# A change to a kernel

A Trainium2 kernel in raw Bass. Each change is traced through the code before it is run; then its result is given, and at the end why.

## The inputs

From the reference program:

~~~python
D_MODEL = 1024
BATCH = 1
SEQ = 256
DEPTH = 2
GRID_W = 64
CTX_LEN = 256
HEAD_DIM = 64
ROPE_THETA = 10000.0
Q_BLOCK = 128
EPS = 1e-6
B_WIDTH = D_MODEL // 4
B_GROUPS = 4
B_GROUP_DIM = B_WIDTH // B_GROUPS
POOL_WINDOWS = (2, 4, 8, 16)
A_WIDTH = D_MODEL - B_WIDTH
A_Q_HEADS = A_WIDTH // HEAD_DIM
A_KV_HEADS = A_Q_HEADS // 3
A_GROUP = A_Q_HEADS // A_KV_HEADS
A_KV_WIDTH = A_KV_HEADS * HEAD_DIM
A_IN_WIDTH = A_WIDTH + 2 * A_KV_WIDTH + B_WIDTH
D_CH = D_MODEL // 4
C_QK_DIM = HEAD_DIM
C_V_DIM = 2 * HEAD_DIM
C_WIDTH = D_MODEL - D_CH
C_HEADS = C_WIDTH // C_V_DIM
CONV_WIDTH = 31
C_IN_WIDTH = 3 * C_WIDTH + 2 * D_CH
FFN_HIDDEN = -(-8 * D_MODEL // (3 * 256)) * 256
ALPHA = (2.0 * DEPTH) ** 0.25
BETA = (8.0 * DEPTH) ** -0.25
F32 = jnp.float32
N_MEM = 256
N_MIXERS = 2
D_MIX = D_MODEL
ML_HEADS = 4
ML_HEAD_DIM = 192
ML_WIDTH = ML_HEADS * ML_HEAD_DIM
ML_CHUNK = 64
RG_WIDTH = 768
RG_BLOCKS = 8
RG_BLOCK_DIM = RG_WIDTH // RG_BLOCKS
RG_CONV = 4
RG_C = 8.0
def setup_inputs(seed=0):
    out = dict(first_inputs(seed))
    for name, value in second_inputs(seed + 1).items():
        if name != "x":
            out[name + "_2"] = value
    return out
def setup_inputs(seed=0):
    import zlib
    import numpy as np
    out = dict(_drawn_inputs(seed))
    spreads = {}
    factors = {'ab_q_gain': 8.0,
     'ab_k_gain': 8.0,
     'ab_pool_scale': 8.0,
     'cd_lambda_q1': 4.581,
     'cd_lambda_k1': 8.0,
     'cd_lambda_q2': 8.0,
     'cd_lambda_k2': 8.0,
     'cd_subln_gain': 8.0,
     'cd_conv_b': 8.0,
     'cd_conv_ln_g': 8.0,
     'cd_conv_ln_b': 8.0,
     'ada_b': 4.349,
     'mlstm_norm_g_2': 8.0,
     'rglru_conv_b_2': 7.358,
     'rglru_b_a_2': 22.698,
     'rglru_b_x_2': 8.0,
     'ln1_b_2': 3.363,
     'peer_w_q_2': 7.512,
     'peer_subkeys_2': 7.503,
     'peer_u_2': 8.0,
     'peer_v_2': 7.542,
     'ln2_b_2': 3.558}
    for name, (base, spread) in spreads.items():
        noise = np.random.default_rng([zlib.crc32(name.encode()), seed]).standard_normal(out[name].shape)
        drawn = base * np.exp(spread * noise) if base else spread * noise
        out[name] = __import__('jax').numpy.asarray(drawn.astype(out[name].dtype))
    for name, factor in factors.items():
        out[name] = (out[name] * factor).astype(out[name].dtype)
    return out
~~~

## The kernel

This version passes the check below. Parts that the changes do not touch are left out, as marked.

~~~python
import math
from contextlib import ExitStack
import numpy as np
import concourse.bass as bass
from concourse import mybir
ALU = mybir.AluOpType
ACT = mybir.ActivationFunctionType
F32 = mybir.dt.float32
F32R = mybir.dt.float32r
BF16 = mybir.dt.bfloat16
U32 = mybir.dt.uint32
AX_X = mybir.AxisListType.X
P = 128
D = 1024
T = 256
KD = D // P
DEPTH = 2
HD = 64
FFN = 2816
FH = FFN // P
ALPHA = (2.0 * DEPTH) ** 0.25
# ... lines 22 to 28 left out
RB = 96
NRB = 8
RG_C = 8.0
MH = 4
MDH = 192
PH = 8
# ... lines 35 to 38 left out
R = 6
SPLIT = 3
QUARTER = D // 4
PHASES = 3
CTX, LAT = 0, 1
Q_ORDER = [0, 3, 1, 4, 2, 5, 6, 9, 7, 10, 8, 11]
def const_layout():
# ... lines 46 to 52 stand in the diff
def param_layout():
    at, off = {}, 0
# ... lines 55 to 79 left out
def stages_of(engine, before):
    n = 0
    for name, engines in STAGES:
        if name == before:
            return n
        n += engine in engines
    raise KeyError(before)
# ... lines 87 to 108 left out
READ, WRITE = 12, 16
# ... lines 110 to 115 left out
        for _ in range(ADA_AFTER[l][n]):
# ... lines 117 to 122 left out
        for _ in range(n):
# ... lines 124 to 152 left out
def first_block(stage):
    total = 0
    for name, tensor, n, *_ in WEIGHTS:
        if name == stage:
            return total
        total += blocks_of(tensor, n)
    raise KeyError(stage)
def blocks_in(stage):
    return sum(blocks_of(tensor, n) for name, tensor, n, *_ in WEIGHTS if name == stage)
# ... lines 162 to 167 left out
def split_before(stage):
    total = 0
    for name, tensor, n, *_ in WEIGHTS:
        if name == stage:
            return total
        if name.startswith("out"):
            total += n - (tensor != "rg_out_r")
        total += 0 if n else weight_blocks(tensor) - (len(PLAIN) if tensor.startswith("peer") else 0)
    raise KeyError(stage)
class Chain:
    def __init__(self, eng, sem):
        self.eng, self.sem, self.n = eng, sem, 0
# ... lines 180 to 186 left out
    def steps(self, eng, n, unit, step, phases=2):
# ... lines 188 to 195 left out
        base = self.at
# ... lines 197 to 209 left out
def program(nc, a, out, spread_rows):
    ctx = ExitStack()
    with ctx:
        def sb(name, shape, dt=F32):
            return ctx.enter_context(nc.sbuf_tensor(name, shape, dt))
        def sem(name):
            return ctx.enter_context(nc.semaphore(name))
        C_AT, C_N = const_layout()
        Q_AT, Q_N = param_layout()
        ring = sb("ring", [P, R, D])
# ... lines 220 to 222 left out
        res = sb("res", [P, KD, T])
# ... lines 224 to 228 left out
        cols = sb("cols", [P, 128])
        neg_lam = sb("neg_lam", [P, 1])
        eps_col = sb("eps_col", [P, 2])
        arena = sb("arena", [P, 24064])
        w_split = sb("w_split", [P, SPLIT, 2, D], F32R)
        x_split = sb("x_split", [P, 2, KD, T], F32R)
        h_split = sb("h_split", [P, PHASES, 2, T], F32R)
        ps = ctx.enter_context(nc.psum_tensor("ps", [P, 8, 512], F32))
        wide = ps[:, 0:4, :].rearrange("p b (c n) -> p (b c) n", c=2)
        pair = ps[:, 4:6, :]
        single = ps[:, 6:8, :]
        def const(name, rows=P, lo_row=0):
            lo, hi = C_AT[name]
            return consts[lo_row:lo_row + rows, lo:hi]
        def param(name, i=0, rows=P, n=1):
            lo = Q_AT[name][0] + i
            return params[0:rows, lo:lo + n]
        def part(off, *dims):
            v = arena[:, off:off + int(np.prod(dims))]
            if len(dims) == 2:
                v = v.rearrange("p (a b) -> p a b", a=dims[0])
            elif len(dims) == 3:
                v = v.rearrange("p (a b c) -> p a b c", a=dims[0], b=dims[1])
            return v
# ... lines 253 to 261 left out
        later_kv = consts[:, C_AT["cos"][0]:C_AT["inv_count"][1]].rearrange("p (j t) -> p j t", j=4)
# ... lines 263 to 266 left out
        conv_in = part(12288, 2, T + 2 * CPAD)
        ada_row = part(WORK + 5120, 2 * QUARTER)
# ... lines 269 to 275 stand in the diff
        REST = AHEAD * T
        chosen = res[:, 0:3, :]
        four = res[:, 4:8, :]
# ... lines 279 to 313 left out
        stage = {e: sem(f"{n}_stages") for e, n in (("p", "tensor"), ("a", "scalar"), ("v", "vector"), ("g", "gpsimd"))}
        loaded = sem("loaded")
        filled = [sem(f"slot{i}_filled") for i in range(R)]
        block_used = sem("block_used")
        later_kept = sem("later_memory_kept")
# ... lines 319 to 329 left out
        res_ready, ln_mean, ln_centred, ln_squared, ln_var, ln_scaled, ln_x, x_high = (sem(n) for n in (
            "res_ready", "ln_mean", "ln_centred", "ln_squared", "ln_var", "ln_scaled", "ln_x", "x_high"))
        w_high, w_low = sem("weights_high"), sem("weights_low")
        tile_high, tile_low = sem("tile_high"), sem("tile_low")
        x_low, ln_later, mod_ready = sem("x_low"), sem("ln_later"), sem("mod_ready")
# ... lines 335 to 342 left out
        mn_v, mn_p, mn_a = sem("mnorm_v"), sem("mnorm_p"), sem("mnorm_a")
# ... lines 344 to 356 left out
        coef_made, coef_high, coef_ready, gelu_made = (sem(n) for n in (
# ... lines 358 to 363 stand in the diff
            if beside(l, n):
# ... lines 365 to 371 left out
            return ps[:, ada_bank(l, n), QUARTER:QUARTER + 2 * KD]
# ... lines 373 to 378 stand in the diff
                if n:
                    eng.wait_ge(stage[e], n)
# ... lines 381 to 417 left out
        def out_tiles(l, n):
            lo = n * T if l == 0 else 0
            if l < 3:
                return [(mixed[:, k, lo:lo + T], P) for k in range(KD)]
            return [(mixed[:, k, 0:T], P) for k in (8, 9)] + [(mixed[0:RB, k, 0:T], RB) for k in range(NRB)]
# ... lines 423 to 430 left out
        def _(sp):
# ... lines 432 to 444 left out
                def one(i, par, b):
                    for j in range(unit):
                        fetch(w_in, (i + 2) * unit + j, b[j])
                    fetch(w_out, i, b[unit])
# ... lines 449 to 455 left out
            def stream_peer(l):
# ... lines 457 to 473 left out
                for b in range(2):
                    sp.wait_ge(g_stored[b], 8 * (T // WRITE) * (l + 1))
# ... lines 476 to 480 left out
            for _, name, n, *lo in WEIGHTS:
                if n:
                    stream(a[name], n, lo[0] if lo else 0)
                elif name.startswith("ffn"):
# ... lines 485 to 490 stand in the diff
            g_ = nc.gpsimd
            def pool_windows():
                enter(pool, "attend0")
# ... lines 494 to 521 left out
            def choose(l):
# ... lines 523 to 547 left out
                pool.drain().then_inc(stage["g"], 1)
            for l in (2, 3):
# ... lines 550 to 553 left out
                if l == 2:
                    pool.dma_start(res[:, :, :], a["mem"]).then_inc(mem_loaded, 16)
                pool.dma_start(subk[:, :, :], a[f"subk{l - 2}"]).then_inc(subk_loaded, 16)
# ... lines 557 to 566 stand in the diff
            n_out = [0, 0]
            n_unit, n_ln, n_hid, n_mean, n_back, n_split, n_tile = [0], [0], [0], [0], [0], [0], [0]
            mm = nc.tensor.matmul
            def leave():
                pe.drain().then_inc(stage["p"], 1)
            def wait_filled(blk):
                slot, turn, _, _ = blk
                pe.wait_ge(filled[slot], (turn + 1) * 16)
            def ada_block(l, n, k, blk):
# ... lines 576 to 580 left out
                last.then_inc(block_used, 1)
# ... lines 582 to 588 left out
            def ada(l):
# ... lines 590 to 601 left out
                def one(n, par, b):
                    for k in range(KD):
                        wait_filled(b[k])
                        for q in range(4):
                            last = mm(ps[32 * q:32 * (q + 1), par, 0:QUARTER], cond_wide[:, k, :],
                                      ring[:, b[k][0], q * QUARTER:(q + 1) * QUARTER], start=(k == 0), stop=(k == KD - 1))
                        last.then_inc(block_used, 1)
                    if n:
                        turn(n - 1)
                place.steps(pe, 2, KD, one)
                turn(1)
# ... lines 613 to 618 stand in the diff
                        wait_filled(b[0])
# ... lines 620 to 624 left out
                        w = ring[:, b[0][0], 0:KD * width].rearrange("p (k c) -> p k c", k=KD)
# ... lines 626 to 632 stand in the diff
                            for t in range(nt // P):
# ... lines 634 to 637 left out
                        last.then_inc(block_used, 1)
# ... lines 639 to 722 left out
            def attend(l):
# ... lines 724 to 786 left out
                if l == 2:
# ... lines 788 to 793 left out
                    pe.wait_ge(mn_v, 1)
# ... lines 795 to 804 left out
                    later(1)
# ... lines 806 to 811 stand in the diff
                scores(0)
                scores(1)
                for i in range(n):
# ... lines 815 to 822 left out
                            place.steps(pe, 1, 1, lambda _, par, b: (wait_filled(b[0]), ada_block(m // (6 * KD), m // KD % 6, m % KD, b[0])))
# ... lines 824 to 829 stand in the diff
                    if piece is not None:
# ... lines 831 to 836 stand in the diff
                        last = mm(wide[:, m, :], ring[0:rows, blk[0], m * P:(m + 1) * P], rhs,
                                  start=(m % 2 == 0), stop=False, skip_group_check=True)
                    else:
                        for p, (wp, rp) in enumerate(((0, 0), (0, 1), (1, 0))):
                            last = mm(wide[:, m, :], w_split[0:rows, blk[3], wp, m * P:(m + 1) * P],
                                      h_split[0:rows, i % PHASES, rp, :], start=False, stop=(final and p == 2),
                                      skip_group_check=True)
# ... lines 844 to 851 left out
            def out_project(name, tiles, lo=0, hi=None):
                hi = len(tiles) if hi is None else hi
                if lo == 0 and name != f"out0{LAT}":
                    enter(pe, name)
                base = split_before(name)
                def one(i, par, b):
                    rhs, rows = tiles[i]
                    if i == 0:
                        wait_filled(b[0])
                    else:
                        pe.wait_ge(w_low, base + i)
                        pe.wait_ge(tile_low, n_tile[0] + i)
                    last = accumulate(i, rhs, b[0], rows, i == len(tiles) - 1)
                    last.then_inc(block_used, 1)
                for i in range(lo, hi):
                    place.steps(pe, 1, 1, lambda _, par, b: one(i, par, b))
# ... lines 868 to 873 stand in the diff
                    last = mm(pair[:, 0, 0:T], const("mean_d"), res[:, k, :], start=(k == 0), stop=(k == KD - 1))
                last.then_inc(ln_mean, 1)
                if between:
                    between()
                for k in range(KD):
                    pe.wait_ge(ln_squared, 4 * n_ln[0] + k // 2 + 1)
                    last = mm(pair[:, 1, 0:T], const("mean_d"), work[:, k * T:(k + 1) * T],
# ... lines 881 to 892 stand in the diff
                            last.then_inc(bank_ready, 1)
                last.then_inc(block_used, 1)
            def split_ready(k):
                pe.wait_ge(x_low, KD * n_split[0] + k + 1)
            def hidden(name, n, unit, between=None):
                base, w_base = n_hid[0], split_before(name) - first_block(name)
                def go_in_first(blks):
                    for k in range(KD):
                        split_ready(k)
                        for j, b in enumerate(blks):
                            if k == 0:
                                pe.wait_ge(w_low, b[2] + (w_base + 1))
                            last = passes(ps[:, 4, j * T:(j + 1) * T], b[3], k * P, [x_split[:, i, k, :] for i in range(2)],
                                          k == 0 and j == 0, k == KD - 1, shared=True)
                            if k == KD - 1:
                                last.then_inc(block_used, 1)
                    n_split[0] += 1
                def go_in(t, ph, blks):
                    if not isinstance(t, int) or t >= PHASES:
                        pe.wait_ge(hid_ready, t + (base - 2))
                    for j, b in enumerate(blks):
# ... lines 914 to 917 left out
                        last.then_inc(block_used, 1)
                def go_out(t, ph, b, first=False, final=False):
                    pe.wait_ge(hid_ready, t + (base + 1))
                    pe.wait_ge(w_low, b[2] + (w_base + 1))
                    token_rows(ph, b, first, final)
                def both(i, ph, b, first=False):
                    go_in(i + 2, (ph + 2) % PHASES, b[0:unit])
                    go_out(i, ph, b[unit], first)
                place.steps(pe, 1, unit, lambda _, ph, b: go_in_first(b))
                place.steps(pe, 1, unit, lambda _, ph, b: go_in(1, 1, b))
                place.steps(pe, 1, unit + 1, lambda i, ph, b: both(0, 0, b, first=True))
                place.steps(pe, n - 3, unit + 1, lambda i, ph, b: both(i + 1, (ph + 1) % PHASES, b), PHASES)
# ... lines 930 to 940 stand in the diff
                        last = nc.tensor.transpose(wide[:, m, r * P:(r + 1) * P], by_token[:, r, m * P:(m + 1) * P],
                                                   const("ident"))
                    if m % 2:
                        last.then_inc(back_ready, 1)
                n_back[0] += 1
# ... lines 946 to 1017 left out
            def peer(l):
# ... lines 1019 to 1038 left out
                def go_in(u, bank, blk, split):
                    if not isinstance(u, int) or u >= 2:
                        pe.wait_ge(gelu_made, u + (KEYS * lb - 1))
                    pe.wait_ge(w_low, split)
# ... lines 1043 to 1045 left out
                    last.then_inc(block_used, 1)
                def plain_in(u, blk):
                    wait_filled(blk)
# ... lines 1049 to 1053 left out
                    last.then_inc(block_used, 1)
                def early_in(u, blk):
                    if u in PLAIN:
# ... lines 1057 to 1066 stand in the diff
                        bank = 2 * (s % 2) + half
                        if s >= 2:
# ... lines 1069 to 1082 left out
                    place.steps(pe, 1, 1, lambda _, par, b: early_in(u, b[0]))
                def first_query_and_input(b):
# ... lines 1085 to 1091 stand in the diff
                            query_last.then_inc(block_used, 1)
                        input_last = mm(ps[:, 4, 0:T], ring[:, b[1][0], k * P:(k + 1) * P], x[:, LAT, k, :],
                                        start=(k == 0), stop=(k == KD - 1))
                    input_last.then_inc(block_used, 1)
# ... lines 1096 to 1103 left out
                for u in range(QUERIES, AHEAD):
                    if u == QUERIES + U_PICK - 3:
                        turn_picks()
                    if 0 <= u - (QUERIES + U_PICK) < U_SPREAD:
# ... lines 1108 to 1122 stand in the diff
                project_early(l)
# ... lines 1124 to 1128 left out
                tiles = lambda n: out_tiles(l, n)
# ... lines 1130 to 1136 left out
            for l in (2, 3):
# ... lines 1138 to 1146 left out
                if l == 2:
                    pe.wait_ge(mem_loaded, 16)
                    project(res, PROJECT_MEMORY)
                    gate_columns()
                leave()
# ... lines 1152 to 1158 stand in the diff
            def parts(b):
                for blk in b:
                    part_of(blk)
# ... lines 1162 to 1167 left out
            def one(i, ph, b):
                parts(b)
                make(i + 3, ph)
# ... lines 1171 to 1174 left out
        def _(act):
# ... lines 1176 to 1180 left out
            def project(name, runs, at, done):
                done += first_block(name)
                for first, n, _, nt, _, width in runs:
                    def one(i):
                        for par in range(2):
                            act.wait_ge(block_used, 2 * i + (done + par + 1))
                            lo = at + (first + par) * 512
                            dst = arena[0:width, lo + i * 1024:lo + i * 1024 + nt] if isinstance(i, int) else \
                                arena[0:width, bass.ds(i * 1024 + lo, nt)]
                            f(dst, pair[0:width, par, 0:nt], ACT.Copy).then_inc(tile_out[par], 1)
# ... lines 1191 to 1274 left out
            def root(dst, src, eps):
                f(dst, src, ACT.Sqrt, bias=eps_col[0:dst.shape[0], eps:eps + 1]).then_inc(rooted, 1)
# ... lines 1277 to 1284 left out
            def attend(l):
# ... lines 1286 to 1288 left out
                if l == 1:
                    for k in range(2):
                        f(mixed[:, 6 + k, 0:T], conved[:, k, :], ACT.Silu,
                          bias=param("conv_bb", k), scale=param("conv_g", k))
                def exps(i):
# ... lines 1294 to 1297 left out
                    for r in range(2):
                        last = f(probs[:, i % 2, r, 0:units[i]["nk"]], scores_at(i, units[i]["nk"])[:, r, :], ACT.Exp,
                                 bias=cols[:, 8 + b + r:9 + b + r], scale=HD ** -0.5,
# ... lines 1301 to 1310 left out
                def heads(i):
                    act.wait_ge(o_ready, base + i + 1)
# ... lines 1313 to 1319 stand in the diff
                    exps(1)
                    turned(0)
                    act.wait_ge(mn_v, 1)
# ... lines 1323 to 1360 left out
                n_unit[0] += n
# ... lines 1362 to 1367 stand in the diff
                for q in range(4):
                    act.wait_ge(ln_centred, 4 * n_ln[0] + q + 1)
                    f(work[:, q * 2 * T:(q + 1) * 2 * T].rearrange("p (k t) -> p k t", k=2), res[:, 2 * q:2 * q + 2, :],
                      ACT.Square).then_inc(ln_squared, 1)
                if between:
                    between()
                act.wait_ge(ln_var, n_ln[0] + 1)
# ... lines 1375 to 1386 stand in the diff
                act.wait_ge(filled[slot], (turn + 1) * 16)
                act.wait_ge(block_used, seq - lag)
                f(w_split[0:rows, w, 0, :], ring[0:rows, slot, :], ACT.Copy).then_inc(w_high, 1)
            def out_highs(name, tiles, lo=1, hi=None):
                place.at = first_block(name) + lo
                for i in range(lo, hi or len(tiles)):
                    tile, rows = tiles[i]
                    place.steps(act, 1, 1, lambda _, par, b: high_of(b[0], SPLIT - 1, rows))
                    f(h_split[0:rows, i % PHASES, 0, :], tile, ACT.Copy).then_inc(tile_high, 1)
# ... lines 1396 to 1399 left out
            def ahead(l, u):
                if u in PLAIN:
                    return
                place.at = first_block(f"hidden{l}") + (2 * u + 1 if u < QUERIES else u + QUERIES)
                place.steps(act, 1, 1, lambda _, par, b: high_of(b[0], 5 if 0 < u < QUERIES else SPLIT - 1))
            def hidden(name, n, unit, s, l):
# ... lines 1406 to 1415 left out
                def one(t, ph):
                    act.wait_ge(block_used, after_input(name, t, unit))
                    if not isinstance(t, int) or t >= PHASES:
                        act.wait_ge(hid_ready, t + (base - 2))
# ... lines 1420 to 1431 stand in the diff
                    else:
                        act.wait_ge(block_used, first_block(name) + blocks_in(name))
                    f(by_token[:, i // 2, (i % 2) * 512:(i % 2 + 1) * 512], ps[:, i, :], ACT.Copy).then_inc(rows_kept, 1)
                n_back[0] += 1
            def peer(l):
                name = f"hidden{l}"
                lb = l - 2
                first, w_base = first_block(name), split_before(name)
                high = high_of
                def gelu(u, at, bank, used):
                    act.wait_ge(block_used, used)
                    if not isinstance(u, int) or u >= AHEAD:
                        act.wait_ge(coef_made, u + (KEYS * lb + 1 - AHEAD))
                    dst = early[:, at, :] if isinstance(at, int) else \
# ... lines 1446 to 1469 left out
                for u in range(QUERIES, AHEAD - 2):
# ... lines 1471 to 1476 left out
                    if u == QUERIES + U_PICK - 2:
                        for t in range(2):
                            act.wait_ge(k_turn, 2 * lb + t + 1)
                            f(chosen[:, :, t * P:(t + 1) * P], single[:, t, 0:3 * P].rearrange("p (a b) -> p a b", a=3),
                              ACT.Copy).then_inc(k_keep, 1)
# ... lines 1482 to 1488 left out
                def both(i, at, par, b):
                    high(b[0], SPLIT - 1)
                    high(b[1], SPLIT - 1)
                    gelu(i + AHEAD, at, par % 2, b[0][2])
                place.steps(act, AHEAD, 2, lambda i, par, b: both(i, i, par, b), 2)
# ... lines 1494 to 1502 stand in the diff
            f(cols[:, 34:36], cols[:, 32:34], ACT.Exp).then_inc(lam_exp, 1)
# ... lines 1504 to 1524 left out
            for l in (2, 3):
# ... lines 1526 to 1538 left out
                if l == 2:
                    enter(act, "mlstm")
                    for h in range(MH):
# ... lines 1542 to 1545 left out
                        for c in range(2):
                            at = (2 * (h % 2) + c) * T
                            f(work[:, at:at + T], pair[:, h % 2, 0:T], ACT.Exp, scale=-1.0,
                              bias=cols[:, c * MH + h:c * MH + h + 1]).then_inc(m_weight, 1)
                        f(work[:, 1024 + (h % 2) * T:1024 + (h % 2 + 1) * T], pair[:, h % 2, T:2 * T],
                          ACT.Exp).then_inc(m_weight, 1)
# ... lines 1552 to 1559 stand in the diff
            chain = Chain(dve, chain_v)
            place = RingPlace()
            n_unit, n_ln, n_follow, n_hid, n_sq, n_root, n_back, n_tile = [0], [0], [0], [0], [0], [0], [0], [0]
            v = nc.vector
            def leave():
                dve.drain().then_inc(stage["v"], 1)
            def inverse_root(t):
                n_root[0] += 1
                dve.wait_ge(rooted, n_root[0])
                chain(v.reciprocal(t, t))
# ... lines 1570 to 1738 left out
            def gated_sum(name, s, l, part_):
# ... lines 1740 to 1743 left out
                for k in range(KD):
                    complete(name, k)
                    v.scalar_tensor_tensor(res[:, k, :], wide[:, k, :], mod[:, l, part_ * KD + k, j:j + 1],
                                           res[:, k, :], ALU.mult, ALU.add).then_inc(res_ready, 1)
            def complete(name, k):
                if name.startswith("hidden"):
                    dve.wait_ge(back_ready, 4 * n_back[0] + k // 2 + 1)
                    n_back[0] += k == KD - 1
                elif k < KD - 2:
# ... lines 1753 to 1763 stand in the diff
                for q in range(4):
                    two = res[:, 2 * q:2 * q + 2, :]
                    v.tensor_tensor(two, two, over(pair[:, 0, 0:T], 2), ALU.subtract).then_inc(ln_centred, 1)
                if prepare:
                    prepare()
                if follow == "shift":
# ... lines 1770 to 1774 left out
                    gain, shift = cols[:, 96:96 + KD], cols[:, 104:104 + KD]
                inverse_root(work[:, 4096:4096 + T])
                dve.wait_ge(ln_centred, 4 * (n_ln[0] + 1))
                scaled = h2 if follow == "shift" else res
# ... lines 1779 to 1807 left out
            def early_low(l, u):
                if u in PLAIN:
                    return
                name = f"hidden{l}"
                place.at = first_block(name) + (2 * u + 1 if u < QUERIES else u + QUERIES)
                place.steps(dve, 1, 1, lambda _, par, b: low_of(b[0], split_before(name) + splits_to(u) + 1))
# ... lines 1814 to 1826 left out
                def one(t, ph):
                    dve.wait_ge(gate_ready, t + (base + 1))
                    swiglu(t, ph).then_inc(hid_made, 1)
                    dve.wait_ge(hid_made, t + (base + 1))
                    if not isinstance(t, int) or t >= PHASES:
                        dve.wait_ge(block_used, after_output(name, t - PHASES, unit))
                    v.tensor_copy(h_split[:, ph, 0, :], hid[:, ph, :]).then_inc(hid_high, 1)
                    dve.wait_ge(hid_high, t + (base + 1))
                    v.tensor_tensor(h_split[:, ph, 1, :], hid[:, ph, :], h_split[:, ph, 0, :].bitcast(F32),
                                    ALU.subtract).then_inc(hid_ready, 1)
# ... lines 1837 to 1966 left out
            def peer(l):
# ... lines 1968 to 2061 left out
                def weighed(j, blk, lag):
# ... lines 2063 to 2066 left out
                    ph = j % PHASES
# ... lines 2068 to 2071 left out
                    dve.wait_ge(block_used, blk[2] - lag)
                    v.tensor_copy(h_split[:, ph, 0, :], coef[:, ph, :]).then_inc(coef_high, 1)
                    dve.wait_ge(coef_high, j + (KEYS * lb + 1))
                    v.tensor_tensor(h_split[:, ph, 1, :], coef[:, ph, :], h_split[:, ph, 0, :].bitcast(F32),
                                    ALU.subtract).then_inc(coef_ready, 1)
                def both(j, b):
                    weighed(j, b[0], 5)
                    for blk in b:
                        low(blk, blk[2] + (w_base - first - EARLY + splits_to(AHEAD) + 1))
                def tail(j, blk):
                    weighed(j, blk, 2)
                    low(blk, blk[2] + (w_base - first - EARLY + splits_to(AHEAD) + 1))
                place.at = first + EARLY
                for j in range(PAIRS):
# ... lines 2086 to 2093 stand in the diff
                v.tensor_copy(keys, chosen[:, 0:2, :])
# ... lines 2095 to 2162 left out
            for l in (2, 3):
# ... lines 2164 to 2167 left out
                    rglru()
# ... lines 2169 to 2176 stand in the diff
    c = np.zeros((P, n), np.float32)
    def put(name, value):
# ... lines 2179 to 2184 stand in the diff
    put("mean_192", np.full((P, P), 1.0 / MDH))
    put("mean_192_half", np.kron(np.eye(2), np.ones((HD, 1)))[:, :, None] * np.full(P, 1.0 / MDH))
# ... lines 2187 to 2191 left out
        axis, half, i = (f % HD) // 32, (f % 32) // 16, f % 16
# ... lines 2193 to 2206 left out
    put("iota", np.tile(np.arange(P), (P, 1)))
    pick = np.zeros((P, 4, 2))
# ... lines 2209 to 2212 left out
    rows = np.zeros((MH, MH, P))
    for h in range(MH):
        rows[h, h] = 1.0
# ... lines 2216 to 2223 left out
def by_row(w, rows=P):
# ... lines 2225 to 2235 left out
    def put(name, value):
        lo, hi = at[name]
        prm[:value.shape[0], lo:hi] = value
# ... lines 2239 to 2318 left out
~~~

## The check

Each version is built for the chip and then run in the instruction-level simulator with its race detector on. The run must end, and the outputs must be finite and agree with the reference within bounds. A version can fail by a data race, a semaphore race, a deadlock, NaN or inf, wrong values, a read of memory that it has not written, or a refusal by the build. The simulator fills memory that was never written with NaN and refuses most reads of bytes that still belong to an earlier tile.

## Change 1, to the kernel above

~~~diff
--- before.py
+++ after.py
@@ -46,7 +46,7 @@
     at, off = {}, 0
     for name, n in (("ident", P), ("mean_d", P), ("mean_64", P), ("mean_128", P), ("mean_192", P), ("mean_192_half", 2 * P), ("mean_256", P),
                     ("ones", P), ("rot", P), ("cos", T), ("sin", T), ("inv_count", 2 * T), ("iota", P),
-                    ("head_rows", MH * P), ("pick", 8)):
+                    ("head_rows", MH * P), ("pick", 8), ("alpha", P)):
         at[name] = (off, off + n)
         off += n
     return at, off
@@ -269,7 +269,11 @@
         probs = part(WORK, 2, 2, 512)
         probsT = part(WORK + 2048, 2, 1024)
         h2 = part(0, KD, T)
-        by_token_at = {True: part(4096, 2, D), False: part(16384, 2, D)}
+        by_token = part(4096, 2, D)
+        token_rows_at = {"out": part(4096, 2, D), "hidden": part(16384, 2, D)}
+        token_stats = cols[:, 0:24].rearrange("p (r n) -> p r n", r=2)
+        token_moments = cols[:, 24:28].rearrange("p (r n) -> p r n", r=2)
+        token_root, token_shift = cols[:, 28:30], cols[:, 30:32]
         gate = part(2048, PHASES, T)
         hid = part(2048 + PHASES * T, PHASES, T)
         early = part(0, AHEAD, T)
@@ -358,6 +362,9 @@
             "coef_made", "coef_high", "coef_ready", "gelu_made"))
         rooted = sem("rooted")
         sub_inverse, sub_rows = sem("sub_inverse"), sem("sub_rows")
+        token_var, token_scale = sem("token_variance"), sem("token_scale")
+        token_even, token_odd = sem("even_banks_scaled"), sem("odd_banks_scaled")
+        token_turned, token_x, token_xa = sem("token_turned"), sem("token_x"), sem("token_x_by_scalar")
         stored = sem("stored")
         bank_ready, rows_kept, back_ready = sem("bank_ready"), sem("rows_kept"), sem("back_ready")
         def ada_bank(l, n):
@@ -373,6 +380,12 @@
         def rg_sum(g):
             bank = (0, 1, 2, 3, 6, 7, 0, 1)[g // 2]
             return ps[0:RB, bank, (g % 2) * T:(g % 2 + 1) * T]
+        def token_norm_of(name):
+            return ["out21", "hidden2", "out31", "hidden3"].index(name)
+        def token_x_before(n):
+            return 8 * ((n + 1) // 2) + 4 * (n // 2), 4 * (n // 2)
+        def banks_ready_before(n):
+            return 3 * (3 + n)
         def enter(eng, name):
             for e in "pavg":
                 n = stages_of(e, name)
@@ -485,6 +498,12 @@
                     stream_hidden(a[name + "_in"], a[name + "_out"], FH, 2)
                 else:
                     stream_peer(int(name[-1]))
+            for half in range(2):
+                by_vector, by_scalar = token_x_before(token_norm_of("hidden3"))
+                sp.wait_ge(token_x, by_vector + 2 * (half + 1))
+                sp.wait_ge(token_xa, by_scalar + 2 * (half + 1))
+                sp.dma_start(out[:, 4 * half:4 * half + 4, :], x[:, LAT, 4 * half:4 * half + 4, :]).then_inc(stored, 16)
+            sp.wait_ge(stored, 32)
         @block.gpsimd
         def _(pool):
             chain = Chain(pool, chain_g)
@@ -557,10 +576,6 @@
                 if l == 2:
                     causal()
                 choose(l)
-            for e in "pav":
-                pool.wait_ge(stage[e], stages_of(e, f"out3{LAT}") + 1)
-            pool.dma_start(out, x[:, LAT, :, :]).then_inc(stored, 16)
-            pool.wait_ge(stored, 16)
         @block.tensor
         def _(pe):
             place = RingPlace()
@@ -613,6 +628,15 @@
                 leave()
             def x_ready(k):
                 pe.wait_ge(ln_x, KD * (n_ln[0] - 1) + k + 1)
+            def token_x_ready(name, k):
+                n = token_norm_of(name)
+                by_vector, by_scalar = token_x_before(n)
+                if n % 2 == 0:
+                    pe.wait_ge(token_x, by_vector + k + 1)
+                elif k % 2 == 0:
+                    pe.wait_ge(token_xa, by_scalar + k // 2 + 1)
+                else:
+                    pe.wait_ge(token_x, by_vector + k // 2 + 1)
             def project(src, runs, fresh=False):
                 for run, (_, n, t0, nt, form, width) in enumerate(runs):
                     def one(m, par, b):
@@ -626,7 +650,7 @@
                         if form == FEATURES:
                             for k in range(KD):
                                 if fresh and run == 0 and isinstance(m, int) and m == 0:
-                                    x_ready(k)
+                                    token_x_ready("hidden2", k)
                                 last = mm(pair[0:width, par, 0:nt], w[:, k, :], src[:, k, t0:t0 + nt],
                                           start=(k == 0), stop=(k == KD - 1))
                         else:
@@ -806,6 +830,9 @@
                     heads(3)
                     later(2)
                     later(3)
+                    pe.wait_ge(later_kept, 3)
+                    pe.wait_ge(mn_v, 4)
+                    residual()
                     n_unit[0] += n
                     leave()
                     return
@@ -824,6 +851,8 @@
                     if i:
                         heads(i - 1)
                     turn(i)
+                if l == 3:
+                    residual()
                 heads(n - 1)
                 for i in (n - 2, n - 1):
                     piece = piece_beside(l, i)
@@ -831,6 +860,11 @@
                         ada_turn(piece // 6, piece % 6)
                 n_unit[0] += n
                 leave()
+            def residual():
+                for r in range(2):
+                    for k in range(KD):
+                        mm(ps[:, 2 * r + k // 4, (k % 4) * P:(k % 4 + 1) * P], x[:, LAT, k, r * P:(r + 1) * P], const("alpha"),
+                           start=(k % 4 == 0), stop=False, skip_group_check=True)
             def accumulate(i, rhs, blk, rows, final):
                 for m in range(KD):
                     if i == 0:
@@ -868,6 +902,35 @@
                 if hi == len(tiles):
                     n_tile[0] += len(tiles) - 1
                     norm(name)
+            def out_tokens(name, tiles):
+                enter(pe, name)
+                base = split_before(name)
+                def one(i, b):
+                    tile, rows = tiles[i]
+                    if i == 0:
+                        wait_filled(b)
+                        for r in range(2):
+                            for c in range(2):
+                                last = mm(ps[:, 2 * r + c, :], tile[:, r * P:(r + 1) * P], ring[0:rows, b[0], c * 512:(c + 1) * 512],
+                                          start=False, stop=False, skip_group_check=True)
+                        last.then_inc(block_used, 1)
+                    else:
+                        pe.wait_ge(w_low, base + i)
+                        pe.wait_ge(tile_low, n_tile[0] + i)
+                        token_rows(i % PHASES, b, False, i == len(tiles) - 1, rows)
+                for i in range(len(tiles)):
+                    place.steps(pe, 1, 1, lambda _, par, b: one(i, b[0]))
+                n_tile[0] += len(tiles) - 1
+                turn_tokens(name, token_rows_at["out"])
+            def turn_tokens(name, scaled):
+                n = token_norm_of(name)
+                pe.wait_ge(token_even, 2 * (n + 1))
+                for m in range(KD):
+                    if m in (2, 4):
+                        pe.wait_ge(token_odd, 2 * n + m // 2)
+                    for r in range(2):
+                        last = nc.tensor.transpose(wide[:, m, r * P:(r + 1) * P], scaled[:, r, m * P:(m + 1) * P], const("ident"))
+                    last.then_inc(token_turned, 1)
             def norm(name, between=None):
                 for k in range(KD):
                     pe.wait_ge(res_ready, KD * n_ln[0] + k + 1)
@@ -881,12 +944,12 @@
                               start=(k == 0), stop=(k == KD - 1))
                 last.then_inc(ln_var, 1)
                 n_ln[0] += 1
-            def token_rows(ph, b, first, final):
+            def token_rows(ph, b, first, final, rows=P):
                 for r in range(2):
                     for c in range(2):
                         for i, (hp, wp) in enumerate(((0, 0), (0, 1), (1, 0))):
-                            last = mm(ps[:, 2 * r + c, :], h_split[:, ph, hp, r * P:(r + 1) * P],
-                                      w_split[:, b[3], wp, c * 512:(c + 1) * 512],
+                            last = mm(ps[:, 2 * r + c, :], h_split[0:rows, ph, hp, r * P:(r + 1) * P],
+                                      w_split[0:rows, b[3], wp, c * 512:(c + 1) * 512],
                                       start=(first and i == 0), stop=(final and i == 2),
                                       skip_group_check=True)
                         if final and (r, c) != (1, 1):
@@ -930,11 +993,11 @@
                 for t in (n - 2, n - 1):
                     place.steps(pe, 1, 1, lambda _, ph, b, t=t: go_out(t, t % PHASES, b[0], final=(t == n - 1)))
                 n_hid[0] += n
-                turn_back(by_token_at[True])
+                turn_back()
                 norm(name, between)
                 if between is None:
                     leave()
-            def turn_back(by_token):
+            def turn_back():
                 pe.wait_ge(rows_kept, 4 * (n_back[0] + 1))
                 for m in range(KD):
                     for r in range(2):
@@ -1057,10 +1120,10 @@
                         plain_in(u, blk)
                     else:
                         go_in(u, u % 2, blk, w_base + splits_to(u) + 1)
-                def go_out(j, ph, blk, opens=False, final=False):
+                def go_out(j, ph, blk, final=False):
                     pe.wait_ge(coef_ready, j + (KEYS * lb + 1))
                     pe.wait_ge(w_low, blk[2] + (w_base - first - EARLY + splits_to(AHEAD) + 1))
-                    token_rows(ph, blk, opens, final)
+                    token_rows(ph, blk, False, final)
                 def spread(s):
                     pe.wait_ge(hot_ready, U_SPREAD * lb + s + 1)
                     for half in range(2):
@@ -1085,7 +1148,7 @@
                     wait_filled(b[0])
                     wait_filled(b[1])
                     for k in range(KD):
-                        x_ready(k)
+                        token_x_ready(f"out{l}{LAT}", k)
                         query_last = mm(single[:, 0, 0:T], ring[:, b[0][0], k * P:(k + 1) * P], x[:, LAT, k, :],
                                         start=(k == 0), stop=(k == KD - 1))
                         if k == KD - 1:
@@ -1108,15 +1171,15 @@
                         spread(u - (QUERIES + U_PICK))
                     early_input(u)
                 pe.wait_ge(g_kept, 2 * U_SPREAD * (lb + 1))
-                def both(j, ph, bank, b, opens=False):
-                    go_out(j, ph, b[0], opens)
+                residual()
+                def both(j, ph, bank, b):
+                    go_out(j, ph, b[0])
                     go_in(j + AHEAD, bank, b[1], b[1][2] + (w_base - first - EARLY + splits_to(AHEAD) + 1))
-                place.steps(pe, 1, 2, lambda _, par, b: both(0, 0, 0, b, opens=True))
+                place.steps(pe, 1, 2, lambda _, par, b: both(0, 0, 0, b))
                 place.steps(pe, PAIRS - 1, 2, lambda i, par, b: both(i + 1, (par + 1) % PHASES, (par + 1) % 2, b), 6)
                 place.steps(pe, AHEAD - 1, 1, lambda i, par, b: go_out(i + PAIRS, (par + PAIRS) % PHASES, b[0]), 6)
                 place.steps(pe, 1, 1, lambda _, par, b: go_out(KEYS - 1, (KEYS - 1) % PHASES, b[0], final=True))
-                turn_back(by_token_at[False])
-                norm(name)
+                turn_tokens(name, token_rows_at["hidden"])
                 leave()
             ada(0)
             for l in range(2):
@@ -1152,7 +1215,7 @@
                 if l == 2:
                     mlstm()
                 attend(l)
-                out_project(f"out{l}{LAT}", out_tiles(l, LAT))
+                out_tokens(f"out{l}{LAT}", out_tiles(l, LAT))
                 peer(l)
         def hidden_steps(eng, place, name, n, unit, part_of, make, later):
             place.at = first_block(name) + SPLIT
@@ -1313,7 +1376,7 @@
                     f(units[i]["out"], ps[:, 6, (i % 2) * P:(i % 2 + 1) * P], ACT.Copy).then_inc(o_out, 1)
                 def keep_later(m):
                     act.wait_ge(block_used, first_block("attend2") + m + 1)
-                    f(later_kv[:, m, :], ps[:, (1, 2, 3, 7)[m], 0:T], ACT.Copy)
+                    f(later_kv[:, m, :], ps[:, (1, 2, 3, 7)[m], 0:T], ACT.Copy).then_inc(later_kept, 1)
                 n = len(units)
                 if l == 2:
                     exps(0)
@@ -1362,6 +1425,22 @@
                 leave()
             def shifted(s, ln, k12, k):
                 f(x[:, s, k, :], res[:, k, :], ACT.Identity, bias=param(f"ln{ln}b{k12}", k)).then_inc(ln_x, 1)
+            def token_norm(name, l, k12, split):
+                n = token_norm_of(name)
+                scaled = token_rows_at["out" if split else "hidden"]
+                act.wait_ge(token_var, n + 1)
+                root(token_root, token_moments[:, :, 1], 1)
+                act.wait_ge(token_scale, n + 1)
+                for r in range(2):
+                    f(scaled[:, r, 512:D], ps[:, 2 * r + 1, :], ACT.Identity, scale=token_root[:, r:r + 1],
+                      bias=token_shift[:, r:r + 1]).then_inc(token_odd, 1)
+                for k in range(0, KD, 1 if split else 2):
+                    act.wait_ge(token_turned, KD * n + k + 1)
+                    dst = x_split[:, 0, k, :] if split else x[:, LAT, k, :]
+                    f(dst, wide[:, k, :], ACT.Identity, scale=param(f"ln{l}g{k12}", k), bias=param(f"ln{l}b{k12}", k))\
+                        .then_inc(x_high if split else token_xa, 1)
+            def load_root():
+                f(cols[:, 32:33], eps_col[:, 0:1], ACT.Sqrt)
             def norm(name, s, ln, k12, follow=None, prepare=None, between=None):
                 if prepare:
                     prepare()
@@ -1375,12 +1454,10 @@
                 root(work[:, 4096:4096 + T], pair[:, 1, 0:T], 0 if ln < 2 else 1)
                 for k in range(KD):
                     act.wait_ge(ln_scaled, KD * n_ln[0] + k + 1)
-                    if follow != "shift":
-                        shifted(s, ln, k12, k)
                     if follow == "shift":
                         f(x_split[:, 0, k, :], h2[:, k, :], ACT.Identity, bias=cols[:, 104 + k:105 + k]).then_inc(x_high, 1)
-                    elif follow == "split":
-                        f(x_split[:, 0, k, :], res[:, k, :], ACT.Identity, bias=param(f"ln{ln}b{k12}", k)).then_inc(x_high, 1)
+                    else:
+                        shifted(s, ln, k12, k)
                 n_ln[0] += 1
             def high_of(b, lag, rows=P):
                 slot, turn, seq, w = b
@@ -1420,12 +1497,12 @@
                     f(gate[:, ph, :], ps[:, 4 + ph, T:2 * T], ACT.Silu).then_inc(gate_ready, 1)
                 hidden_steps(act, place, name, n, unit, high, one, later)
                 n_hid[0] += n
-                keep_rows(name, by_token_at[True])
+                keep_rows(name)
                 crossed = (l, s) == (0, CTX)
                 norm(name, s, l, 2, between=(lambda: out_highs(f"out0{LAT}", out_tiles(0, LAT), 1, SPLIT)) if crossed else None)
                 if s == LAT:
                     leave()
-            def keep_rows(name, by_token):
+            def keep_rows(name):
                 for i in range(4):
                     if i < 3:
                         act.wait_ge(bank_ready, 3 * n_back[0] + i + 1)
@@ -1494,9 +1571,9 @@
                 place.steps(act, PAIRS - 1 - AHEAD, 2, lambda i, par, b: both(i + AHEAD, i, par, b), 2)
                 place.steps(act, 1, 1, lambda _, par, b: high(b[0], SPLIT - 1))
                 gelu(KEYS - 1, KEYS - 1 - 2 * AHEAD, (KEYS - 1) % 2, first + EARLY + 2 * PAIRS)
+                load_root()
                 place.steps(act, AHEAD - 1, 1, lambda _, par, b: high(b[0], SPLIT - 1))
-                keep_rows(name, by_token_at[False])
-                norm(name, LAT, l, 2)
+                token_norm(name, l, 2, False)
                 leave()
             enter(act, "lambda")
             act.wait_ge(lam_sum, 1)
@@ -1552,8 +1629,10 @@
                     leave()
                 attend(l)
                 enter(act, f"out{l}{LAT}")
+                load_root()
                 out_highs(f"out{l}{LAT}", out_tiles(l, LAT))
-                norm(f"out{l}{LAT}", LAT, l, 1, "split", lambda: ahead(l, 1))
+                ahead(l, 1)
+                token_norm(f"out{l}{LAT}", l, 1, True)
                 peer(l)
         @block.vector
         def _(dve):
@@ -1753,11 +1832,36 @@
                     dve.wait_ge(sum_ready, 3 * (n_ln[0] - n_back[0]) + k // 2 + 1)
                 else:
                     dve.wait_ge(block_used, first_block(name) + blocks_in(name))
-            def plain_sum(name):
-                for k in range(KD):
-                    complete(name, k)
-                    v.scalar_tensor_tensor(res[:, k, :], x[:, LAT, k, :], ALPHA, wide[:, k, :], ALU.mult, ALU.add)\
-                        .then_inc(res_ready, 1)
+            def token_norm(name, l, k12, split):
+                n = token_norm_of(name)
+                scaled = token_rows_at["out" if split else "hidden"]
+                for i in range(4):
+                    if i < 3:
+                        dve.wait_ge(bank_ready, banks_ready_before(n) + i + 1)
+                    else:
+                        dve.wait_ge(block_used, first_block(name) + blocks_in(name))
+                    last = v.bn_stats(token_stats[:, i // 2, 6 * (i % 2):6 * (i % 2) + 6], ps[:, i, :])
+                chain(last)
+                for r in range(2):
+                    last = v.bn_aggr(token_moments[:, r, :], token_stats[:, r, :])
+                last.then_inc(token_var, 1)
+                inverse_root(token_root)
+                v.scalar_tensor_tensor(token_shift, token_moments[:, :, 0], -1.0, token_root, ALU.mult, ALU.mult)\
+                    .then_inc(token_scale, 1)
+                for r in range(2):
+                    v.tensor_scalar(scaled[:, r, 0:512], ps[:, 2 * r, :], token_moments[:, r, 0:1], token_root[:, r:r + 1],
+                                    ALU.subtract, ALU.mult).then_inc(token_even, 1)
+                for k in range(0 if split else 1, KD, 1 if split else 2):
+                    dve.wait_ge(token_turned, KD * n + k + 1)
+                    v.tensor_scalar(x[:, LAT, k, :], wide[:, k, :], param(f"ln{l}g{k12}", k), param(f"ln{l}b{k12}", k),
+                                    ALU.mult, ALU.add).then_inc(token_x, 1)
+                if split:
+                    for k in range(KD):
+                        dve.wait_ge(x_high, KD * n_follow[0] + k + 1)
+                        dve.wait_ge(token_x, token_x_before(n)[0] + k + 1)
+                        v.tensor_tensor(x_split[:, 1, k, :], x[:, LAT, k, :], x_split[:, 0, k, :].bitcast(F32), ALU.subtract)\
+                            .then_inc(x_low, 1)
+                    n_follow[0] += 1
             def norm(name, s, ln, k12, follow=None, prepare=None):
                 gain, shift = param(f"ln{ln}g{k12}", n=KD), param(f"ln{ln}b{k12}", n=KD)
                 dve.wait_ge(ln_mean, n_ln[0] + 1)
@@ -2086,8 +2190,7 @@
                     place.steps(dve, 1, 2, lambda _, par, b: both(j, b))
                 for j in range(PAIRS, KEYS):
                     place.steps(dve, 1, 1, lambda _, par, b: tail(j, b[0]))
-                plain_sum(name)
-                norm(name, LAT, l, 2)
+                token_norm(name, l, 2, False)
                 leave()
             def tables():
                 w, left = chosen[:, 2, :], res[:, 3, :]
@@ -2169,8 +2272,8 @@
                 attend(l)
                 enter(dve, f"out{l}{LAT}")
                 out_lows(f"out{l}{LAT}", out_tiles(l, LAT))
-                plain_sum(f"out{l}{LAT}")
-                norm(f"out{l}{LAT}", LAT, l, 1, "split", lambda: early_low(l, 1))
+                token_norm(f"out{l}{LAT}", l, 1, True)
+                early_low(l, 1)
                 peer(l)
 def constants():
     at, n = const_layout()
@@ -2179,6 +2282,7 @@
         lo, hi = at[name]
         c[:value.shape[0], lo:hi] = value.reshape(value.shape[0], -1)
     put("ident", np.eye(P))
+    put("alpha", ALPHA * np.eye(P))
     put("mean_d", np.full((P, P), 1.0 / D))
     put("mean_64", np.kron(np.eye(2), np.full((HD, HD), 1.0 / HD)))
     put("mean_128", np.full((P, P), 1.0 / P))
~~~

### Trace

1. The diff, hunk by hunk.
- `consts` gains `alpha`, ALPHA times the identity.
- New views: `token_rows_at` (arena 4096 and 16384), `token_stats` cols 0:24, `token_moments` 24:28, `token_root` 28:30, `token_shift` 30:32.
- New semaphores `token_var`, `token_scale`, `token_even`, `token_odd`, `token_turned`, `token_x`, `token_xa`, with three counting helpers.
- The output store moves from `pool` to `sp`, in two halves.
- PE: `token_x_ready` replaces `x_ready` twice. `residual()` seeds banks 0 to 3. `out_tokens` and `turn_tokens` replace `out_project`, `turn_back` and `norm` in layers 2 and 3. `token_rows` gains `rows`, `go_out` loses `opens`.
- ACT: `keep_later` increments `later_kept`. New `token_norm` and `load_root` (cols 32:33). The "split" arm of `norm` goes.
- DVE: `token_norm` replaces `plain_sum` and `norm`.

2. Counts, for n = 0 to 3.
- `token_x` gains 8, 4, 8, 4 and `token_xa` gains 0, 4, 0, 4. `token_x_before` gives (0,0), (8,0), (12,4), (20,4), which matches.
- The store waits for 22 and 6, then 24 and 8: k = 1, 3 with 0, 2, then 5, 7 with 4, 6. Each half is covered.
- `bank_ready` gains 3 per final `token_rows`. `banks_ready_before(0)` = 9 assumes three `hidden` calls in layers 0 and 1, whose callers are left out.
- `token_even`, `token_odd` and `token_turned` gain 2, 2 and 8 per norm, as their waits assume.

3. Are the accumulation bits right? `residual()` writes bank `2*r + k//4`, columns `(k%4)*128`, with `start=(k % 4 == 0)`. The Trainium skill, "PSUM — Partial Sum Buffer", states that a start clears the bits of its whole bank and that a later matmul overwrites where the bit is clear. So k = 0 clears bank 0, k = 1 to 3 overwrite and set their columns, and the `start=False` matmuls then add. The body of PE's `heads`, called between the seed and `out_tokens` in layer 3, is left out; the printed `heads` output uses bank 6.

4. Do the transposes overwrite unread banks? `wide[:, m, :]` is bank m//2, half m%2. For n = 0, m = 0 waits for `token_even` 2, after DVE has read banks 0 and 2. m = 2 (bank 1) waits for `token_odd` 1, and m = 4 for `token_odd` 2, after bank 3 is read. The sources `scaled[:, r, m*128:...]` for m < 4 come from DVE and for m ≥ 4 from both ACT writes. These orders hold.

5. Is PE out of a bank when its first reader starts? `turn_tokens` runs `last.then_inc(token_turned, 1)` after every m.
- For n = 0, m = 0 writes bank 0, columns 0:256, and raises `token_turned` to 1.
- ACT and DVE at k = 0 wait for `KD * n + k + 1` = 1 and read `wide[:, 0, :]`, bank 0, all 128 partitions.
- PE goes on to m = 1, bank 0, columns 256:512, with no wait, since waits stand only at m in (2, 4).
- The PSUM page states that two engines on one bank and quadrant collide even on disjoint columns.
- The passing `turn_back` increments only `if m % 2`, once a bank is complete. The new code drops that guard.
- The same holds at k = 2, 4, 6 against m = 3, 5, 7. Nothing orders these reads against the next transposes.

6. Are ACT and DVE kept apart? With `split` true both loop k = 0 to 7 on the same wait and read the same `wide[:, k, :]`. No semaphore joins them until `x_high`, which DVE waits on after its loop. By the same page, a ScalarE read with a VectorE read of one bank also collides. With `split` false ACT reads k = 0 and DVE k = 1, again the two halves of bank 0, unordered.

7. Same-engine dependencies in DVE `token_norm`.
- `chain(last)` follows the four `bn_stats`; its body is left out.
- `bn_aggr` raises `token_var`, ACT waits on it, `root` raises `rooted`, and `inverse_root` waits on that and chains the reciprocal.
- `scalar_tensor_tensor` and `tensor_scalar` therefore read `token_moments` and `token_root` after their writes.
- `token_shift` reaches ACT through `token_scale`, and `x` and `x_split[:, 0]` reach the subtract through `token_x` and `x_high`. These close.

8. `load_root` writes `cols[:, 32:33]` with no increment. For n = 0 it stands before `out_highs`, and the next call stands in `peer`. The ACT path from the first call ends in `x_high`, and later ACT waits depend on PE work behind it. The earlier use of cols 32:34 in "lambda" lies behind stage drains. Columns 0:24 overlap the attend and mLSTM columns, and DVE writes them after `enter(dve, f"out{l}{LAT}")`. This closes provided the stage list names ACT's attend, and that list is left out.

9. The seed in layer 2. Banks 1, 2 and 3 are read by `keep_later(0..2)`, so `later_kept` 3 covers them if no other line increments it. The semaphore's declaration predates the change, and any other use is left out. Bank 0 rests on `mn_v` 4, whose increments are not printed. In `peer`, `g_kept` precedes `residual()`. In layer 3 the last readers of banks 0 to 3 are left out.

10. Moved calls. ACT `ahead(l, 1)` now precedes `token_norm` and waits for a ring block and `block_used` at seq − 5, which lies inside the out blocks, so no cycle shows. DVE `early_low(l, 1)` comes after `token_norm`, and PE needs it only after `token_x_ready`. In `out_tokens`, i = 0 uses the whole tile as lhsT with `rows` = 128 in both layers. The removed `pool` block took its stage waits along; the `sp` waits of step 2 and `sp.wait_ge(stored, 32)` replace them. In layer 2, `x` must hold the layer-1 result at `residual()`, which `shifted` still writes.

11. Weighing. Counts, bits and data orders close on the printed lines. The fault of step 5 is structural: at `out21` the reads of `wide[:, 0, :]` are released by `token_turned` = 1 while the m = 1 transposes write bank 0 unordered, and step 6 adds ACT against DVE on that bank. The addresses in step 5 are disjoint and step 6 is read against read, so the finding depends on the detector tracking banks rather than bytes; the Trainium skill does not say which. The unseen counts of steps 2 and 9 rank below. The forecast is a PSUM bank conflict in the first token norm.

Verdict before the run: it fails with a data race (chance of passing: 30 in 100).

### Result

The version failed with a data race.

~~~text
PsumBankConflict: PSUM bank conflict (core 0): DVE READ(ps) and the earlier PE WRITE(ps) both use PSUM bank 0, partitions 0-31, and nothing orders them: the earlier instruction is PE instruction #6602 and engine DVE is only synchronized with PE instructions through #6600.
Prior Instruction I-7827 :  PE Matmult out=[dt.float32@ps_set+384:[[4096, 128], [1, 128]]] in=[dt.float32@consts_set:[[3080, 128], [1, 128]], dt.float32@arena_set+5248:[[24064, 128], [1, 128]]] start_tensor_calc=True stop_tensor_calc=True is_transpose=True tile_size=(128, 128) tile_position=(0, 0)  update:S[token_turned]++1
Current Instruction I-19808 : DVE TensorScalarPtr wait:S[token_turned]>=1 out=[dt.float32@x_set+2048:[[4096, 128], [1, 256]]] in=[dt.float32@ps_set:[[4096, 128], [1, 256]], dt.float32@params_set+817:[[881, 128], [1, 1]], dt.float32@params_set+825:[[881, 128], [1, 1]]] op0=AluOpType.mult reverse0=False op1=AluOpType.add reverse1=False apply_transpose=False is_tensor_scalar_addr=False is_scalar_tensor_tensor=False is_tensor_tensor_scan=False negate_second_output=False  update:S[token_x]++1
~~~

## Trying a fix

Steps 5 and 6. Prior PE `#6602`, at `ps_set+384`, is the m = 1 transpose into bank 0; the DVE read's `token_turned>=1` covers only m = 0, `#6600`. Repair: signal whole banks and give each bank one reading engine, for both values of `split`.

~~~diff
--- before.py
+++ after.py
@@ -634,8 +634,8 @@
                 if n % 2 == 0:
                     pe.wait_ge(token_x, by_vector + k + 1)
-                elif k % 2 == 0:
-                    pe.wait_ge(token_xa, by_scalar + k // 2 + 1)
+                elif k // 2 % 2 == 0:
+                    pe.wait_ge(token_xa, by_scalar + k // 4 * 2 + k % 2 + 1)
                 else:
-                    pe.wait_ge(token_x, by_vector + k // 2 + 1)
+                    pe.wait_ge(token_x, by_vector + k // 4 * 2 + k % 2 + 1)
             def project(src, runs, fresh=False):
                 for run, (_, n, t0, nt, form, width) in enumerate(runs):
@@ -931,5 +931,6 @@
                     for r in range(2):
                         last = nc.tensor.transpose(wide[:, m, r * P:(r + 1) * P], scaled[:, r, m * P:(m + 1) * P], const("ident"))
-                    last.then_inc(token_turned, 1)
+                    if m % 2:
+                        last.then_inc(token_turned, 1)
             def norm(name, between=None):
                 for k in range(KD):
@@ -1435,9 +1436,12 @@
                     f(scaled[:, r, 512:D], ps[:, 2 * r + 1, :], ACT.Identity, scale=token_root[:, r:r + 1],
                       bias=token_shift[:, r:r + 1]).then_inc(token_odd, 1)
-                for k in range(0, KD, 1 if split else 2):
-                    act.wait_ge(token_turned, KD * n + k + 1)
-                    dst = x_split[:, 0, k, :] if split else x[:, LAT, k, :]
-                    f(dst, wide[:, k, :], ACT.Identity, scale=param(f"ln{l}g{k12}", k), bias=param(f"ln{l}b{k12}", k))\
-                        .then_inc(x_high if split else token_xa, 1)
+                for k in range(KD) if split else (0, 1, 4, 5):
+                    if split:
+                        act.wait_ge(token_x, token_x_before(n)[0] + k + 1)
+                        f(x_split[:, 0, k, :], x[:, LAT, k, :], ACT.Copy).then_inc(x_high, 1)
+                    else:
+                        act.wait_ge(token_turned, 4 * n + k // 2 + 1)
+                        f(x[:, LAT, k, :], wide[:, k, :], ACT.Identity, scale=param(f"ln{l}g{k12}", k),
+                          bias=param(f"ln{l}b{k12}", k)).then_inc(token_xa, 1)
             def load_root():
                 f(cols[:, 32:33], eps_col[:, 0:1], ACT.Sqrt)
@@ -1852,6 +1856,6 @@
                     v.tensor_scalar(scaled[:, r, 0:512], ps[:, 2 * r, :], token_moments[:, r, 0:1], token_root[:, r:r + 1],
                                     ALU.subtract, ALU.mult).then_inc(token_even, 1)
-                for k in range(0 if split else 1, KD, 1 if split else 2):
-                    dve.wait_ge(token_turned, KD * n + k + 1)
+                for k in range(KD) if split else (2, 3, 6, 7):
+                    dve.wait_ge(token_turned, 4 * n + k // 2 + 1)
                     v.tensor_scalar(x[:, LAT, k, :], wide[:, k, :], param(f"ln{l}g{k12}", k), param(f"ln{l}b{k12}", k),
                                     ALU.mult, ALU.add).then_inc(token_x, 1)
~~~

`token_turned` now gains 4 per norm, each after a complete bank. With `split` only DVE reads the banks and ACT copies from `x`; otherwise ACT takes banks 0 and 2, DVE banks 1 and 3. The totals 8, 4 and 4 stay, as does each half that `sp` awaits. No wait cycle appears. The main risk is an unseen reader of banks 0 to 3 before the layer 3 `residual()`, which the first run never reached; a pass remains likelier. Chance of passing: 70 in 100.

The patched version passed the check.

The pass confirms the patch as a whole; it was not run on a chip. It cures the fault: readers start on whole banks, and every bank of transposes has one reading engine. No run tested the separation of ACT from DVE alone. With `split`, ACT gives up reading PSUM beside DVE and copies `x` after `token_x`; the release of each half bank is also given up. The code printed shows no further place to mend.

## Why change 1 failed

The deciding rule is in the Trainium skill, "PSUM — Partial Sum Buffer": two engines that access one bank and quadrant at once collide even at disjoint columns, reads against reads included, with an error status and mostly wrong reads. A chip would be exposed to this too, wherever the two accesses overlap in time. In the passing kernel, `if m % 2:` before the `back_ready` increment of `turn_back` held readers off until a bank was complete.

The trace in hindsight. Step 5 decided it, and the forecast of a bank conflict in the first token norm held. The message settles step 11's doubt: between two engines in PSUM the detector works by bank and quadrant, not by bytes. The ACT against DVE conflict of step 6 was not reported; the one message printed does not show whether the detector flags a read against a read, and the patched version does not have that pair. Steps 2 (`banks_ready_before`), 3, 7 (`chain`), 8 and 9 rested in part on left-out lines; the patched version keeps that code and passes in the simulator.

To carry over. When a change moves a semaphore increment inside a loop of matmuls or transposes into PSUM, map each trip to its bank and quadrants, and check that each read by another engine is ordered against every write there: release the reader after the last write, or make the next write wait for the read. Check also that no two engines read one bank and quadrant without an order between them.
